# A change to a kernel

A Trainium2 kernel in raw Bass. Each change is traced through the code before it is run; then its result is given, and at the end why.

## The inputs

From the reference program:

~~~python
D_MODEL = 1024
BATCH = 1
SEQ = 256
DEPTH = 2
N_EVEN = (DEPTH + 1) // 2
N_ODD = DEPTH // 2
NORM_EPS = 1e-6
HEAD_DIM = 64
ROPE_DIM = HEAD_DIM // 4
ROPE_THETA = 500000.0
MASK_NEG = -1e30
RWKV_HEADS = 8
RWKV_WIDTH = RWKV_HEADS * HEAD_DIM
RWKV_DECAY_RANK = 32
RWKV_A_RANK = 32
RWKV_GATE_RANK = 96
RWKV_GN_EPS = 64e-5
RWKV_COLS = 3 * RWKV_WIDTH + RWKV_DECAY_RANK + RWKV_A_RANK + RWKV_GATE_RANK
RWKV_SPLITS = [RWKV_WIDTH, 2 * RWKV_WIDTH, 3 * RWKV_WIDTH, 3 * RWKV_WIDTH + RWKV_DECAY_RANK, 3 * RWKV_WIDTH + RWKV_DECAY_RANK + RWKV_A_RANK]
NSA_Q_HEADS = 8
NSA_KV_HEADS = 2
NSA_GROUP = NSA_Q_HEADS // NSA_KV_HEADS
NSA_WIDTH = NSA_Q_HEADS * HEAD_DIM
NSA_KV_WIDTH = NSA_KV_HEADS * HEAD_DIM
NSA_COLS = NSA_WIDTH + 6 * NSA_KV_WIDTH + 3 * NSA_Q_HEADS
NSA_SPLITS = [NSA_WIDTH + i * NSA_KV_WIDTH for i in range(7)]
CMP_BLOCK = 32
CMP_STRIDE = 16
CMP_HIDDEN = 2 * HEAD_DIM
SLC_BLOCK = 64
SLC_TOPN = 16
SLC_Q_CHUNK = 64
WINDOW = 512
WIN_BLOCK = 128
~~~

The reference program's inputs, by name, type and shape:

~~~text
x: float32 [1, 256, 1024]
norm_mix: float32 [2, 1024]
norm_ffn: float32 [2, 1024]
norm_final: float32 [1024]
hyb_w_in: float32 [1, 1024, 3000]
hyb_w_out: float32 [1, 1024, 1024]
rwkv_mu: float32 [1, 1696]
rwkv_w0: float32 [1, 512]
rwkv_w_up: float32 [1, 32, 512]
rwkv_a0: float32 [1, 512]
rwkv_a_up: float32 [1, 32, 512]
rwkv_g_up: float32 [1, 96, 512]
rwkv_k_k: float32 [1, 512]
rwkv_k_a: float32 [1, 512]
rwkv_r_k: float32 [1, 8, 64]
rwkv_gn_w: float32 [1, 512]
rwkv_gn_b: float32 [1, 512]
nsa_pe_k: float32 [1, 32, 64]
nsa_w1_k: float32 [1, 2048, 128]
nsa_b1_k: float32 [1, 128]
nsa_w2_k: float32 [1, 128, 64]
nsa_pe_v: float32 [1, 32, 64]
nsa_w1_v: float32 [1, 2048, 128]
nsa_b1_v: float32 [1, 128]
nsa_w2_v: float32 [1, 128, 64]
ssm_w_in: float32 [1, 1024, 5152]
ssm_conv_w: float32 [1, 4, 3072]
ssm_conv_b: float32 [1, 3072]
ssm_dt_bias: float32 [1, 32]
ssm_a_log: float32 [1, 32]
ssm_d: float32 [1, 32]
ssm_norm_w: float32 [1, 2048]
ssm_w_out: float32 [1, 2048, 1024]
moe_wg: float32 [2, 1024, 4]
moe_bg: float32 [2, 4]
moe_we: float32 [2, 1024, 32]
moe_be: float32 [2, 32]
moe_w_gate: float32 [2, 32, 1024, 512]
moe_w_up: float32 [2, 32, 1024, 512]
moe_w_down: float32 [2, 32, 512, 1024]
~~~

## The kernel

This version passes the check below. Parts that the changes do not touch are left out, as marked.

~~~python
import math
import numpy as np
import concourse.bass as bass
from concourse import mybir
from contextlib import ExitStack
F32 = mybir.dt.float32
F32R = mybir.dt.float32r
U32 = mybir.dt.uint32
I32 = mybir.dt.int32
ALU = mybir.AluOpType
ACT = mybir.ActivationFunctionType
AX = mybir.AxisListType
P = 128
D = 1024
SEQ = 256
HALVES = SEQ // P
KD = D // P
BANK = 512
NEG = -1e30
HEADS, HD = 8, 64
RW = HEADS * HD
W_RANK, A_RANK, G_RANK = 32, 32, 96
RWKV_COLS = 3 * RW + W_RANK + A_RANK + G_RANK
KV = 2
GQ = HEADS // KV
# ... lines 26 to 29 left out
NCMP, CBLK, CSTR = 15, 32, 16
# ... lines 31 to 33 left out
GROUPS = 4
# ... lines 35 to 39 left out
CAP, CAP_S = 64, 32
# ... lines 41 to 44 left out
FIXED = -(-NSLOT // CHUNKS)
BIG = 10
OVER = FIXED + 16
OVER_RING = 2
FIRST_KEY = 16384.0
def columns(spec):
    at, out = 0, {}
    for name, n in spec:
        out[name] = (at, n)
# ... lines 54 to 66 stand in the diff
                       ("ssm_d", DI // P), ("ssm_norm", DI // P),
                       ("rb0", 1), ("rb1", 1)])
ROWS, NROWS = columns([("mix0", D), ("ffn0", D), ("mix1", D), ("ffn1", D), ("final", D), ("gn_w", RW),
                       ("gn_b", RW), ("dt_bias", MH), ("a_log", MH)])
def shape_tables():
    c = np.zeros((P, NCONST), np.float32)
    def put(name, v):
        at, n = CONST[name]
        c[:, at:at + n] = v.reshape(P, n)
    i = np.arange(P)
    put("ident", np.eye(P))
    put("before", (i[:, None] < i[None, :]).astype(np.float32))
    put("upto", (i[:, None] <= i[None, :]).astype(np.float32))
    put("ones", np.ones((P, P)))
    head = np.arange(HEADS)
    put("headones", (i[:, None] // HD == np.arange(2)[None, :]).astype(np.float32))
    put("headsum", np.stack([head[None, :] == 2 * m + i[:, None] // HD for m in range(4)], 1).astype(np.float32))
    spread = np.zeros((P, 4, P), np.float32)
    for m in range(4):
        spread[:HEADS, m, :] = head[:, None] == 2 * m + i[None, :] // HD
    put("headspread", spread)
    loc, pos = i[:, None] % CHK, np.arange(CHK)
    put("ident64", (loc == pos[None, :]).astype(np.float32))
    put("strict_upto", np.concatenate([loc < pos[None, :], loc <= pos[None, :]], 1).astype(np.float32))
    put("slots", np.tile(np.arange(P) % CAP, (P, 1)))
    put("slots_s", np.tile(np.arange(P) % CAP_S, (P, 1)))
    e = np.arange(EXPERTS)
    put("key", np.tile(np.maximum(FIXED - e, 0) * FIRST_KEY - e, (P, 1)))
    put("scankeep", np.tile((np.arange(SEQ) % CHK != 0), (P, 1)))
    put("causal", np.concatenate([np.zeros((P, P)), np.where(i[None, :] <= i[:, None], 0, NEG)], 1))
    tok = i[:, None] + P * np.arange(HALVES)[None, :]
    end = np.arange(NCMP) * CSTR + CBLK - 1
    put("cmpok", (end[None, None, :] <= tok[:, :, None]).astype(np.float32))
    inv = np.power(np.float32(500000.0), -np.arange(ROPE_HALF, dtype=np.float32) * np.float32(2.0 / 16))
    ang = tok[:, :, None].astype(np.float32) * inv
    put("cos", np.cos(ang)), put("sin", np.sin(ang))
    cang = np.zeros((P, ROPE_HALF), np.float32)
    cang[:NCMP] = end[:, None].astype(np.float32) * inv
    put("ccos", np.cos(cang)), put("csin", np.sin(cang))
# ... lines 106 to 111 stand in the diff
    def __init__(self, key, new):
        self.key, self.n, self.new = key, 0, new
    def one(self, mark=None):
        self.n += 1
        if mark is not None:
            assert mark not in self.new, mark
            self.new[mark] = (self.key, self.n)
        return 1
def build(nc, a, known, new):
    ctx = ExitStack()
    sem = lambda name: ctx.enter_context(nc.semaphore(name))
    pe_done, act_done, dve_done, pool_done = sem("pe_done"), sem("act_done"), sem("dve_done"), sem("pool_done")
    sems = {"pe": pe_done, "act": act_done, "dve": dve_done, "pool": pool_done}
    E = {k: Count(k, new) for k in sems}
    PE, AC, DV, PO = E["pe"], E["act"], E["dve"], E["pool"]
    def at(*mark):
        who, n = known.get(mark, ("pe", 1))
        return sems[who], n
# ... lines 130 to 132 left out
    bank = [ctx.enter_context(nc.psum_tensor(f"bank{i}", [P, BANK], F32)) for i in range(4)]
# ... lines 134 to 137 left out
    def C(name, rows=P):
        o, n = CONST[name]
        return cst[0:rows, o:o + n] if o < SHARED else cst_hyb[0:rows, o - SHARED:o - SHARED + n]
    def FT(name, rows=P):
        o, n = FEAT[name]
        return feat[0:rows, o:o + n]
    def row_src(name):
        o, n = ROWS[name]
        return a["rows"][0:1, o:o + n].to_broadcast([P, n])
    turn = {"n": {}, "at": {}, "last": [None] * 8}
    def take(pe, *job, pool=tuple(range(8))):
        n = turn["n"].get(pool, 0)
        turn["n"][pool] = n + 1
        b = pool[n % len(pool)]
        if turn["last"][b] is not None:
            pe.wait_ge(*at("read", *turn["last"][b]))
        turn["last"][b] = job
        new[("bank",) + job] = ("pe", b)
        return bank[b]
    def bank_of(*job):
        return bank[known.get(("bank",) + job, ("pe", 0))[1]]
# ... lines 159 to 172 left out
    def norm_act(act, tag, junk, ss, std):
        from_sums = tag in ("mix1", "final")
        for t in (1, 0) if from_sums else (0, 1):
# ... lines 176 to 181 left out
            nc.scalar.activation(std[:, t:t + 1], ss[:, t:t + 1], ACT.Sqrt, scale=1.0 / D, bias=eps_n[:, 0:1]).then_inc(
                act_done, AC.one(("std", tag, t)))
    def norm_dve(dve, tag, std, rstd, hg, turns=True):
# ... lines 185 to 194 left out
        for t in range(HALVES):
# ... lines 196 to 200 left out
            if turns:
                nc.vector.tensor_scalar(diag[:, t, :], C("ident"), rstd[:, t:t + 1], None, ALU.mult).then_inc(
# ... lines 203 to 215 left out
    def turn_act(act, tag, dst, tiles):
        for t in range(HALVES):
            for q in range(tiles // 4):
                act.wait_ge(*at("turn", tag, t, q))
                nc.scalar.copy(dst[:, 4 * q:4 * q + 4, t * P:(t + 1) * P],
                               bank_of("turn", tag, t, q)[:, :].rearrange("p (k t) -> p k t", k=4)).then_inc(
                    act_done, AC.one(("read", "turn", tag, t, q)))
    s_ld = {n: sem("ld_" + n) for n in ("x", "small", "gain", "w0", "w1", "w2", "par", "nsaw", "wj", "out", "rw", "ident")}
# ... lines 224 to 248 left out
    ux = Area(AREA)("ux", [P, HALVES, KD, P])
# ... lines 250 to 253 left out
    hg_, uT_ = hg_("hg", [P, HALVES, D]), uT_("uT", [P, KD, SEQ])
# ... lines 255 to 272 left out
    wdt = Area(moe.at)("wdt", [P, KD, MH])
    sel = moe("sel", [P, HALVES, 2, CAP])
    gain = Area(moe.at + 4 * 2 * KD * CAP_S)("gain", [P, D])
    xg = moe("xg", [P, 2, KD, CAP])
    selw = moe("selw", [P, HALVES, 2, P])
    selT = moe("selT", [P, 2, SEQ])
    rw = Area(moe.at)("rw", [P, KD, LW])
# ... lines 280 to 303 left out
    def chunk_at(n):
        s, i = divmod(n, CHUNKS)
# ... lines 306 to 321 left out
    def main_piece(layer, s, c):
        n = unit_of(s, c)
        landed, count = LANDED[layer, n]
        return n % NSLOT, raw_main[landed], count
    hyb = Area(AREA)
    R4 = lambda name: hyb(name, [P, 4, SEQ])
    nsac = hyb("nsac", [P, HALVES, 4 * HD])
    zlo, lo3 = hyb("zlo", [P, 2, SEQ + 1]), hyb("lo3", [P, 2, SEQ])
# ... lines 330 to 336 stand in the diff
    par = hyb("par", [P, 4 * RW])
    hyb_fed = int((hyb.at - 2 * 4 * RW - AREA) // SLOT_BYTES)
    rn = hyb("rn", [HEADS, SEQ])
    rkw = hyb("rkw", [P, 4, 2])
    qT = hyb("qT", [P, 4, SEQ])
    kT = hyb("kT", [P, 2, KV, SEQ])
    cmpv = hyb("cmpv", [NCMP, KV, HD])
    kcT = hyb("kcT", [P, KV, NCMP])
    cpen = hyb("cpen", [P, HALVES, NCMP])
    pc = hyb("pc", [P, 2, HALVES, 4, NCMP])
# ... lines 347 to 362 left out
    zz = hyb("zz", [P, 12, SEQ])
    gate = hyb("gate", [P, HALVES, RW])
    uT = hyb("uT", [P, KD, SEQ])
    qk = hyb("qk", [P, HALVES, 2 * HEADS, HD])
    bon = hyb("bon", [P, HALVES, HEADS])
    st8 = hyb("st8", [P, HALVES, HEADS])
    hyb_half = hyb.slots()
    mixr = hyb("mixr", [P, HALVES, RW])
# ... lines 371 to 376 stand in the diff
    w1 = front[:, :].rearrange("p (l m) -> p l m", m=P)
    ar = front[:, 0:2 * D].rearrange("p (c x s) -> p c x s", c=4, x=2)
    vt = front[:, 2 * D:3 * D].rearrange("p (t d) -> p t d", t=HALVES)
    kt = front[:, 3 * D:4 * D].rearrange("p (t d) -> p t d", t=HALVES)
    pre = flat(uT[:, 0:4, :], "k", "t").rearrange("p (t d) -> p t d", t=HALVES)
    SL = HALVES * HEADS
    ring_ = flat(wr[:, :, :, :], "g", "k", "n")
    akr, xr_, wu = (ring_[:, 2 * D * i:2 * D * (i + 1)].rearrange("p (n x s) -> p n x s", n=SL, x=2) for i in range(3))
# ... lines 385 to 394 left out
    S = dd[:, :, :].rearrange("p j (c s) -> p j c s", c=4)
# ... lines 396 to 400 left out
    pcT = flat(mixr[0:NCMP, :, :], "t", "d").rearrange("p (n s) -> p n s", s=P)
# ... lines 402 to 412 left out
    UNITS = [(t, br, g) for t in range(HALVES) for br in range(2) for g in range(KV)]
# ... lines 414 to 417 left out
    at64 = lambda q: slice(CHK * q, CHK * q + CHK)
    head = lambda e, c: slice((2 * c + e) * HD, (2 * c + e + 1) * HD)
    chunk = lambda t, q: slice(t * P + CHK * q, t * P + CHK * (q + 1))
    tok = lambda t: slice(t * P, (t + 1) * P)
    with nc.Block(name="hyb", no_gpsimd_drain=True) as block:
        @block.sync
        def _(sp):
# ... lines 425 to 443 left out
            for x, n in enumerate("kv"):
                load(sp, "nsaw", w1[HD * x:HD * x + HD, :, :], a["nsa_w1_" + n][0].rearrange("(l d) m -> d l m", d=HD))
# ... lines 446 to 464 left out
        def _(dve):
# ... lines 466 to 471 left out
            def shifted(g, j):
# ... lines 473 to 476 left out
                for c in (c0, c0 + 1):
                    go(V.scalar_tensor_tensor(out=zz[:, c, :], in0=zz[:, c, :], scalar=FT("mu")[:, c:c + 1],
                                              in1=z[:, c, 1:SEQ + 1], op0=ALU.mult, op1=ALU.add), "zz", c)
            def shifted_lo(i, n, mu):
                dve.wait_ge(*at("read", "lo", i))
                did(V.tensor_tensor(lo3[0:n, i, :], zlo[0:n, i, 0:SEQ], zlo[0:n, i, 1:SEQ + 1], ALU.subtract))
                go(V.scalar_tensor_tensor(out=lo3[0:n, i, :], in0=lo3[0:n, i, :], scalar=FT(mu, n),
# ... lines 484 to 491 left out
            def scores(i):
# ... lines 493 to 496 left out
                mask = C("causal")[:, P:2 * P] if t == 0 else C("causal")
# ... lines 498 to 516 left out
            def compressed_turned(t):
                if t:
                    dve.wait_ge(*at("oc", 0))
                for e in range(2):
                    dve.wait_ge(*at("pcT", t, e))
                    go(V.tensor_copy(pcT[:, 4 * e:4 * e + 4, :],
                                     bank_of("pcT", t, e)[0:NCMP, :].rearrange("p (n s) -> p n s", n=4)),
                       "read", "pcT", t, e)
            nc.vector.memset(eps_n[:, 0:1], 1e-6)
            nc.vector.memset(eps_n[:, 1:2], GN_EPS)
# ... lines 527 to 532 stand in the diff
            norm_dve(dve, "mix0", std, rstd, u)
            dve.wait_ge(s_ld["small"], 48)
            ok = C("cmpok").rearrange("p (t n) -> p t n", t=HALVES)
            go(V.tensor_scalar(cpen[:, :, :], ok, 1.0, 1e30, ALU.subtract, ALU.mult))
            did(V.tensor_tensor(rkw[:, :, :], rep(C("headones"), 4), rep(FT("r_k"), 2, 2), ALU.mult), "rkw")
            dve.wait_ge(*at("read", "nsa", 1, 1))
            trig = [rep(C(n).rearrange("p (t d) -> p t d", t=HALVES), 2 * HEADS, 2) for n in ("cos", "sin")]
            rope(qk[:, :, :, :], *trig,
                 [rp[:, i].rearrange("p t (n d) -> p t n d", d=ROPE_HALF) for i in range(4)], "rope")
            dve.wait_ge(s_ld["nsaw"], 16 * 6)
            dve.wait_ge(*at("read", "cT"))
            for g in range(KV):
                for half in range(2):
                    go(V.tensor_tensor(blk[:, 16 * half:16 * half + 16, g * NCMP:(g + 1) * NCMP],
                                       cT[:, g, 16 * half:16 * half + 16 * NCMP].rearrange("d (n b) -> d b n", b=16),
                                       rep(pe_[:, 16 * half:16 * half + 16], NCMP, 2), ALU.add), "blk", g, half)
# ... lines 549 to 551 left out
            for x in range(2):
                dve.wait_ge(*at("hsg", x))
                go(V.tensor_tensor(hid[:, x, :], hid[:, x, :], hsg[:, x, :], ALU.mult), "hid", x)
            shifted(NK, 1)
            dve.wait_ge(dve_done, DV.n)
            go(V.tensor_tensor(kk[:, :, :], k4, rep(FT("k_k"), SEQ, 2), ALU.mult))
            dve.wait_ge(*at("cmp"))
            go(V.tensor_copy(cmpk[:, :, :, :], rep(bank_of("cmp")[0:NCMP, 0:2 * HD].rearrange(
                "p (g d) -> p g d", g=KV), 2, 2)))
            did(V.tensor_copy(cmpv[:, :, :], bank_of("cmp")[0:NCMP, 2 * HD:4 * HD].rearrange("p (g d) -> p g d", g=KV)),
                "read", "cmp")
            ctrig = [rep(C(n, NCMP), 2 * KV) for n in ("ccos", "csin")]
            rope(cmpk[:, :, :, :].rearrange("p g x d -> p (g x) d"), *ctrig,
                 [crp[:, i, :].rearrange("p (n d) -> p n d", d=ROPE_HALF) for i in range(4)], "crope")
            for c in range(4):
                dve.wait_ge(*at("dcy", c))
                go(V.tensor_tensor_scan(cum[:, c, :], C("scankeep"), dcy[:, c, :], 0.0, ALU.mult, ALU.add))
# ... lines 569 to 573 left out
            go(V.tensor_copy(kcT[:, :, :], bank_of("kcT")[:, 0:KV * NCMP].rearrange("p (g n) -> p g n", g=KV)),
# ... lines 575 to 577 left out
            did(V.scalar_tensor_tensor(out=kp[:, :, :], in0=amt[:, :, :], scalar=-1.0, in1=rep(FT("k_a"), SEQ, 2),
# ... lines 579 to 585 left out
            for e in range(2):
                dve.wait_ge(*at("sc", e))
                for t in range(HALVES):
                    go(V.scalar_tensor_tensor(out=pc[:, e, t], in0=bank_of("sc", e)[
                        :, 4 * NCMP * t:4 * NCMP * (t + 1)].rearrange("p (m c) -> p m c", m=4), scalar=SCALE,
# ... lines 591 to 594 left out
            go(V.tensor_tensor(pcs, pcs, rep(cmx[:, :], NCMP, 2), ALU.subtract), "cexp_in")
# ... lines 596 to 610 left out
            go(V.tensor_copy(scl[:, :, :], dd[:, :, :].rearrange("p c (j s) -> p c j s", s=CHK)[:, :, :, CHK - 1]),
# ... lines 612 to 621 left out
            did(V.tensor_tensor(pcs, pcs, rep(cmx[:, :], NCMP, 2), ALU.mult))
# ... lines 623 to 628 left out
            lev0, levT = C("lev0"), C("levT").rearrange("p (l s) -> p l s", s=CHK)
            pair = C("strict_upto").rearrange("p (x s) -> p x s", x=2)
            for e in range(2):
                dve.wait_ge(*at("nn", e))
                go(V.tensor_tensor(split(tri)[:, :, e],
                                   bank_of("nn", e)[:, :].rearrange("p (t c s) -> p t c s", t=HALVES, c=4),
                                   rep(rep(lev0, 4), HALVES), ALU.mult), "read", "nn", e)
            dve.wait_ge(dve_done, DV.n)
            go(V.tensor_tensor(tri, tri, rep(C("ident64"), SL), ALU.add), "tri0")
# ... lines 638 to 646 left out
            go(V.tensor_tensor(lv[:, 1], nrb[:, :, 0, :], rep(levT[:, 1], SL), ALU.mult), "lvl", 1)
            did(V.tensor_tensor(triT, nrb[:, :, 0, :], rep(levT[:, 0], SL), ALU.mult))
            go(V.tensor_tensor(triT, triT, rep(C("ident64"), SL), ALU.add), "triT0")
# ... lines 650 to 656 left out
            def masked(l):
                if l > 1:
                    dve.wait_ge(*at("prod", l - 1, 1))
                go(V.tensor_tensor(lv[:, (l + 1) % 2], nrb[:, :, 0, :], rep(levT[:, l + 1], SL), ALU.mult),
                   "lvl", l + 1)
            def grown(l):
                for g in range(2):
                    for name, dst in (("dT", tri), ("dTT", triT)):
# ... lines 665 to 668 left out
                        go(V.tensor_tensor(sl, bank_of(name, l, g)[:, :].rearrange("p (c s) -> p c s", s=CHK), sl,
# ... lines 670 to 712 left out
            new[("read", "g", 0)] = new[("S", 1)]
            def maps(j):
                dve.wait_ge(*at("qm", j))
                both = bank_of("qm", j)[:, :].rearrange("p (c x s) -> p c x s", c=4, x=2)
                if j < NCHK - 1:
                    go(V.tensor_tensor(mt[:, j - 1], both[:, :, 1, :], rep(C("ident64"), 4), ALU.add), "mt", j)
                go(V.tensor_tensor(qt[:, j], both[:, :, 0, :], ar[:, :, 1, CHK * j:CHK * (j + 1)], ALU.add), "qt", j)
                new[("read", "qm", j)] = ("dve", DV.n)
# ... lines 721 to 725 left out
                did(V.tensor_tensor(S[:, j + 1], gs[:, j - 1], rep(scl[:, :, j], HD, 2), ALU.mult), "S", j + 1)
# ... lines 727 to 733 left out
            for t in range(HALVES):
                rows = slice(0, P) if t else slice(CHK, P)
                dve.wait_ge(*at("read", "y", t))
                for e in range(2):
                    dve.wait_ge(*at("qs", t, e))
                    go(V.tensor_tensor(byhead(mixr[rows, t, :])[:, e], byhead(mixr[rows, t, :])[:, e],
                                       bank_of("qs", t, e)[rows, 0:256].rearrange("p (c i) -> p c i", c=4),
# ... lines 741 to 759 left out
        def _(act):
# ... lines 761 to 764 left out
            A.copy(junk[:, 0:1], h[:, 0, 0:1]).then_inc(act_done, AC.one())
            new[("h", "mix0", 0)] = new[("h", "mix0", 1)] = ("act", AC.n)
            norm_act(act, "mix0", junk, ss, std)
            turn_act(act, "mix0", uT, KD)
            def columns_read(g, j):
                act.wait_ge(*at("feat", g, j))
                A.copy(z[:, 4 * g + 2 * j:4 * g + 2 * j + 2, 1:SEQ + 1],
                       bank_of("feat", g, j)[:, :].rearrange("p (c t) -> p c t", c=2)).then_inc(
                    act_done, AC.one(("read", "feat", g, j)))
            def exps(i):
                t, br, g = UNITS[i]
                act.wait_ge(*at("nmx", i))
                for n in range(GQ):
                    s = pr[:, i % 2, n, 0:P * (t + 1)]
                    A.activation(s, s, ACT.Exp, bias=nmx[:, i, n:n + 1], accum_out=den[:, i, n:n + 1]).then_inc(
                        act_done, AC.one())
                new[("exp", i)] = ("act", AC.n)
            def weights_read(i):
                for q in range(UNITS[i][0] + 1):
# ... lines 784 to 786 left out
                    A.copy(pT[:, i % 2, 4 * q:4 * q + 4, :], bank_of("ptT", i, q)[:, :].rearrange(
                        "p (n s) -> p n s", n=4)).then_inc(act_done, AC.one(("read", "ptT", i, q)))
            for t in range(HALVES):
                act.wait_ge(*at("nsa", 0, t))
                A.copy(qk[:, t, 0:HEADS, :], bank_of("nsa", 0, t)[:, :].rearrange("p (n d) -> p n d", d=HD)).then_inc(
                    act_done, AC.one(("read", "nsa", 0, t)))
            for t in range(HALVES):
                act.wait_ge(*at("nsa", 1, t))
                b = bank_of("nsa", 1, t)
                A.copy(qk[:, t, HEADS:2 * HEADS, :].rearrange("p (n x) d -> p n x d", x=2),
                       rep(b[:, 0:4 * HD].rearrange("p (n d) -> p n d", d=HD), 2, 2)).then_inc(act_done, AC.one())
                A.copy(nsac[:, t, :], b[:, 4 * HD:8 * HD]).then_inc(act_done, AC.one(("read", "nsa", 1, t)))
            for t in range(HALVES):
                act.wait_ge(*at("nsa", 2, t))
                A.copy(nsav[:, t, :], bank_of("nsa", 2, t)[:, 0:VG]).then_inc(act_done, AC.one(("read", "nsa", 2, t)))
            act.wait_ge(*at("cT"))
            A.copy(cT[:, :, :], bank_of("cT")[:, :].rearrange("p (g t) -> p g t", g=KV)).then_inc(
                act_done, AC.one(("read", "cT")))
            for i, (c0, n) in enumerate(LO):
                act.wait_ge(*at("lo", i))
                A.copy(zlo[0:n, i, 1:SEQ + 1], bank_of("lo", i)[0:n, 0:SEQ]).then_inc(
                    act_done, AC.one(("read", "lo", i)))
            for j in range(2):
                act.wait_ge(*at("qT", j))
                A.copy(qT[:, 2 * j:2 * j + 2, :], bank_of("qT", j)[:, :].rearrange("p (n t) -> p n t", n=2)).then_inc(
                    act_done, AC.one(("read", "qT", j)))
            for br in range(2):
                act.wait_ge(*at("kT", br))
                A.copy(kT[:, br, :, :], bank_of("kT", br)[:, :].rearrange("p (n t) -> p n t", n=2)).then_inc(
                    act_done, AC.one(("read", "kT", br)))
            act.wait_ge(*at("zlo", 0))
            A.activation(lo3[0:W_RANK, 0, :], lo3[0:W_RANK, 0, :], ACT.Tanh).then_inc(act_done, AC.one(("tanh",)))
            act.wait_ge(*at("zlo", 1))
            A.activation(lo3[0:G_RANK, 1, :], lo3[0:G_RANK, 1, :], ACT.Sigmoid).then_inc(act_done,
                                                                                      AC.one(("sgate",)))
# ... lines 822 to 834 stand in the diff
                i = A.activation(kk2[:, c, :], k4[:, c, :], ACT.Square, scale=FT("k_k")[:, c:c + 1])
            i.then_inc(act_done, AC.one(("kk2",)))
            for name, dst, bias in (("wup", dcy, "w0"), ("aup", amt, "a0")):
                for j in range(2):
                    act.wait_ge(*at(name, j))
                    for c in (2 * j, 2 * j + 1):
                        A.activation(dst[:, c, :], bank_of(name, j)[:, (c % 2) * SEQ:(c % 2 + 1) * SEQ], ACT.Sigmoid,
                                     bias=FT(bias)[:, c:c + 1]).then_inc(
                            act_done, AC.one(("dcy" if dst is dcy else "amt", c)))
                    new[("read", name, j)] = ("act", AC.n)
# ... lines 845 to 853 left out
            for t in range(HALVES):
                act.wait_ge(*at("gup", t))
                A.copy(gate[:, t, :], bank_of("gup", t)[:, :]).then_inc(act_done, AC.one(("read", "gup", t)))
# ... lines 857 to 863 left out
            def attention_read(t):
                act.wait_ge(*at("attended", 2 * t + 1))
                A.copy(srcn[:, :, tok(t)].rearrange("p (m e) t -> p e m t", e=2),
# ... lines 867 to 869 left out
            def by_slot(name, dst, t):
                act.wait_ge(*at(name, t))
                A.copy(dst[:, slot(t, 0, 0):slot(t, 2, 0), :].rearrange("p (e c) s -> p e c s", e=2),
                       byslot(bank_of(name, t))).then_inc(act_done, AC.one(("read", name, t)))
            def by_token(name, dst, t):
                act.wait_ge(*at(name, t))
                A.copy(dst[:, t, :], bank_of(name, t)[:, :]).then_inc(act_done, AC.one(("read", name, t)))
            def products_read(l):
                for g in range(2):
# ... lines 879 to 881 left out
                    A.copy(prod[:, HEADS * g:HEADS * g + HEADS, :],
                           bank_of("prod", l, g)[:, :].rearrange("p (c s) -> p c s", s=CHK)).then_inc(
                        act_done, AC.one(("read", "prod", l, g)))
            act.wait_ge(*at("bon"))
            A.copy(bon[:, :, :], bank_of("bon")[:, 0:2 * HEADS].rearrange("p (t n) -> p t n", t=2)).then_inc(
# ... lines 887 to 905 left out
            for t in range(HALVES):
                act.wait_ge(*at("akv", t))
                A.copy(xr_[:, slot(t, 0, 0):slot(t, 2, 0), 1, :],
# ... lines 909 to 918 left out
            for t in range(HALVES):
                act.wait_ge(*at("wu", t, 0))
                A.copy(wu[:, slot(t, 0, 0):slot(t, 0, 4), :, :],
# ... lines 922 to 924 left out
            for j in range(1, NCHK - 1):
                act.wait_ge(*at("g", j))
                A.copy(gs[:, j - 1], bank_of("g", j)[:, 0:256].rearrange("p (c i) -> p c i", c=4)).then_inc(
# ... lines 928 to 932 left out
            for t in range(HALVES):
                act.wait_ge(*at("gnsum", t))
                A.activation(st8[:, t, :], st8[:, t, :], ACT.Sqrt, scale=1.0 / HD, bias=eps_n[:, 1:2]).then_inc(
                    act_done, AC.one(("gnsqrt", t)))
            for t in range(HALVES):
                act.wait_ge(*at("turnr", t))
                A.copy(srcr[:, :, tok(t)], bank_of("turnr", t)[:, :].rearrange("p (k t) -> p k t", k=4)).then_inc(
                    act_done, AC.one(("read", "turnr", t)))
        @block.tensor
        def _(pe):
            T = nc.tensor
            left, right = (0, 1, 2, 3), (4, 5, 6, 7)
            inner, held = (0, 1, 2), (3,)
            ident = C("ident")
# ... lines 947 to 949 left out
            def by_tokens(g, n):
                w = weights(g)
                for t in range(HALVES):
                    b = take(pe, "nsa", g, t, pool=left)
                    for k in range(KD):
                        i = T.matmul(b[:, 0:n], uT[:, k, tok(t)], w[:, k, 0:n], start=(k == 0), stop=(k == KD - 1))
                    i.then_inc(pe_done, PE.one(("nsa", g, t)))
            def by_channels(g, kind, j):
                w = weights(g)
                b = take(pe, "feat", kind, j, pool=left)
                for c in range(2):
                    for k in range(KD):
                        i = T.matmul(b[:, c * SEQ:(c + 1) * SEQ], w[:, k, (2 * j + c) * P:(2 * j + c + 1) * P],
                                     uT[:, k, :], start=(k == 0), stop=(k == KD - 1))
                i.then_inc(pe_done, PE.one(("feat", kind, j)))
                if j:
                    new[("group", g)] = ("pe", PE.n)
# ... lines 967 to 971 left out
            turn_pe(pe, "mix0", u, KD)
# ... lines 973 to 976 left out
            new[("group", 0)] = ("pe", PE.n)
            by_tokens(1, 512)
            new[("group", 1)] = ("pe", PE.n)
            by_tokens(2, VG)
            pe.wait_ge(*at("read", "nsa", 1, 1))
            turned(("cT",), [nsac[:, t, tok(g)] for g in range(KV) for t in range(HALVES)], left)
            for x, (o, m) in enumerate(LO):
                b = take(pe, "lo", x, pool=left)
                for k in range(KD):
                    i = T.matmul(b[0:m, 0:SEQ], wr[:, 0, k, o:o + m], uT[:, k, :], start=(k == 0), stop=(k == KD - 1))
                i.then_inc(pe_done, PE.one(("lo", x)))
            new[("group", 2)] = ("pe", PE.n)
            pe.wait_ge(*at("rope"))
            two = lambda t, n: flat(qk[:, t, n:n + 2, :], "n", "d")
            for j in range(2):
                turned(("qT", j), [two(t, 4 * j + 2 * m) for m in range(2) for t in range(HALVES)], left)
            for br in range(2):
# ... lines 994 to 1012 stand in the diff
            pe.wait_ge(*at("tanh"))
            for x, name in enumerate(("wup", "aup")):
                lo = slice(W_RANK * x, W_RANK * (x + 1))
                for j in range(2):
                    b = take(pe, name, j, pool=right)
                    for c in (2 * j, 2 * j + 1):
                        i = T.matmul(b[:, (c % 2) * SEQ:(c % 2 + 1) * SEQ], par[lo, c * P:(c + 1) * P], lo3[lo, 0, :],
                                     start=True, stop=True)
                    i.then_inc(pe_done, PE.one((name, j)))
            pe.wait_ge(*at("hid", 1))
            b = take(pe, "cmp", pool=left)
            for x in range(2):
                for g in range(KV):
                    i = T.matmul(b[0:NCMP, (2 * x + g) * HD:(2 * x + g + 1) * HD],
                                 hid[:, x, g * NCMP:(g + 1) * NCMP], w2[:, x, :], start=True, stop=True)
# ... lines 1028 to 1030 left out
            for c in range(4):
                i = T.matmul(b[0:HEADS, 0:SEQ], C("headsum")[:, HEADS * c:HEADS * c + HEADS], kk2[:, c, :],
# ... lines 1033 to 1035 left out
            b = take(pe, "kcT", pool=left)
            for g in range(KV):
                i = T.transpose(b[:, g * NCMP:(g + 1) * NCMP], flat(cmpk[:, g, :, :], "x", "d"),
                                ident[0:NCMP, 0:NCMP])
            i.then_inc(pe_done, PE.one(("kcT",)))
            by_channels(4, NR, 0)
            def scores(i):
                t, br, g = UNITS[i]
                w = P * (t + 1)
                bs = [take(pe, "s", i, e, pool=left if i < 2 else inner) for e in range(2)]
                for m in range(2):
                    for e in range(2):
                        o = T.matmul(bs[e][:, m * w:(m + 1) * w], qT[at64(e), 2 * g + m, tok(t)],
# ... lines 1049 to 1051 left out
            def weights_turned(i):
                pe.wait_ge(*at("weighted", i))
                for q in range(UNITS[i][0] + 1):
                    turned(("ptT", i, q), [pr[:, i % 2, n, tok(q)] for n in range(GQ)], inner if i else left)
            out = {}
            def attended(pair):
                t, br, _ = UNITS[2 * pair]
                for g in range(KV):
# ... lines 1060 to 1062 left out
                for q in range(t + 1):
                    for g in range(KV):
                        v0 = br * KV * HD + g * HD
# ... lines 1066 to 1069 left out
            def compressed_turned(t):
                for e in range(2):
                    pe.wait_ge(*at("pc", e))
                    b = take(pe, "pcT", t, e, pool=inner)
                    for m in range(4):
                        i = T.transpose(b[0:NCMP, m * P:(m + 1) * P], pc[:, e, t, m, :], ident)
                    i.then_inc(pe_done, PE.one(("pcT", t, e)))
            def compressed_out(t):
                pe.wait_ge(*at("read", "pcT", t, 1))
                weights = pcT.rearrange("p (e m) s -> p e m s", e=2)
                for g in range(KV):
# ... lines 1081 to 1086 left out
            bs = [take(pe, "sc", e, pool=left) for e in range(2)]
            for t in range(HALVES):
                for m in range(4):
                    for e in range(2):
                        i = T.matmul(bs[e][:, (4 * t + m) * NCMP:(4 * t + m + 1) * NCMP], qT[at64(e), m, tok(t)],
# ... lines 1092 to 1101 left out
            for j in range(2):
                b = take(pe, "rnb", j, pool=right)
                for c in (2 * j, 2 * j + 1):
                    i = T.matmul(b[:, (c % 2) * SEQ:(c % 2 + 1) * SEQ], C("headspread", HEADS)[:, c * P:(c + 1) * P],
# ... lines 1106 to 1109 left out
            def against(name, left_):
                for t in range(HALVES):
                    bs = [take(pe, name, t, e, pool=right) for e in range(2)]
                    for c in range(4):
                        for e in range(2):
                            for q in range(2):
                                i = T.matmul(bs[e][at64(q), 2 * c * CHK:2 * (c + 1) * CHK].rearrange(
# ... lines 1117 to 1121 left out
            bs = [take(pe, "nn", e, pool=right) for e in range(2)]
            for t in range(HALVES):
                for c in range(4):
                    for e in range(2):
                        for q in range(2):
                            i = T.matmul(bs[e][at64(q), (t * 4 + c) * CHK:(t * 4 + c + 1) * CHK],
# ... lines 1128 to 1147 left out
            def squares(b, g, left_, right_):
                for s in range(HEADS):
                    for q in range(2):
                        i = T.matmul(b[at64(q), s * CHK:(s + 1) * CHK], left_[at64(q), HEADS * g + s, :],
# ... lines 1152 to 1217 left out
            for t in range(HALVES):
                pe.wait_ge(*at("read", "dTT", LAST, t))
                for e in range(2):
                    b = take(pe, "wu", t, e, pool=right)
                    for c in range(4):
                        for q in range(2):
                            i = T.matmul(b[at64(q), 2 * c * CHK:2 * (c + 1) * CHK], triT[at64(q), slot(t, e, c), :],
# ... lines 1225 to 1236 left out
            def queries(j):
                t, q = j // 2, j % 2
                b = take(pe, "qm", j, pool=right)
                for c in range(4):
                    for e in range(2):
                        i = T.matmul(b[at64(e), 2 * c * CHK:2 * (c + 1) * CHK], wu[at64(q), slot(t, e, c), 0, :],
# ... lines 1243 to 1255 left out
            def carried(j, bs, last):
                q = j % 2
                for c in range(4):
                    for e in range(2):
                        i = T.matmul(bs[e][at64(q), c * HD:(c + 1) * HD], qt[at64(e), j, c, :], S[at64(e), j, c, :],
# ... lines 1261 to 1263 left out
            def step(j):
# ... lines 1265 to 1286 left out
            step(1)
# ... lines 1288 to 1290 left out
            step(2)
# ... lines 1292 to 1297 left out
            js = [[take(pe, "join", "hyb", t, c, pool=left) for c in range(2)] for t in range(HALVES)]
# ... lines 1299 to 1332 left out
    def experts(layer, then):
        tag = f"ffn{layer}"
        new[("h", tag, 0)] = new[("h", tag, 1)] = ("dve", DV.n)
        ids = C("slots")[:, 0:EXPERTS]
# ... lines 1337 to 1341 left out
        def router_act(act):
# ... lines 1343 to 1345 left out
            turn_act(act, tag, uT_, KD)
            act.wait_ge(*at("logits", tag))
            S.activation(lgT[:, :], bank_of("logits", tag)[:, 0:SEQ], ACT.Identity, bias=FT(f"rb{layer}")).then_inc(
                act_done, AC.one(("read", "logits", tag)))
            act.wait_ge(*at("de", tag))
            for t in range(HALVES):
                S.activation(gex[:, t, :], bank_of("folded", tag)[:, t * LG:t * LG + EG], ACT.Exp, bias=ngm[:, t:t + 1],
# ... lines 1353 to 1355 left out
        def router_pe(pe):
            T = nc.tensor
            for t in range(HALVES):
                pe.wait_ge(*at("h", tag, t))
                for n in range(2):
                    i = T.matmul(bank[ACC[2 * t + n]][:, :], C("ident"), h[:, t, n * BANK:(n + 1) * BANK], start=True,
                                 stop=False)
            i.then_inc(pe_done, PE.one(("opened", tag)))
            turn_pe(pe, tag, hg_, KD, pool=FREE)
# ... lines 1365 to 1367 left out
            for k in range(KD):
                lo = LW * (k % 2)
                i = T.matmul(b[lo:lo + LW, 0:SEQ], rw[:, k, :], uT_[:, k, :], start=(k < 2), stop=(k >= KD - 2))
            i.then_inc(pe_done, PE.one(("logits", tag)))
            pe.wait_ge(*at("read", "logits", tag))
            b = take(pe, "folded", tag, pool=(TURN_BANK,))
            for t in range(HALVES):
                i = T.matmul(b[:, t * LG:(t + 1) * LG], lgT[:, t * P:(t + 1) * P], C("ident64")[:, 0:LG], start=True,
                             stop=True)
            i.then_inc(pe_done, PE.one(("folded", tag)))
            for j in range(3):
                T.matmul(bank[GU_BANK][:, :], C("ident"), cst[:, 0:BANK], start=True, stop=True)
            pe.wait_ge(*at("hit", tag))
            b = take(pe, "rank", tag, pool=(SIDE_BANK,))
            T.matmul(b[:, 0:HALVES * EXPERTS], C("before"), hit[:, :, :], start=True, stop=False)
            T.matmul(b[:, EXPERTS:2 * EXPERTS], C("ones"), hit[:, 0, :], start=False, stop=True).then_inc(
                pe_done, PE.one(("rank", tag)))
            b = take(pe, "count", tag, pool=(Y_BANK,))
            for t in range(HALVES):
                i = T.matmul(b[:, 0:EXPERTS], C("ones"), hit[:, t, :], start=(t == 0), stop=(t == HALVES - 1))
            i.then_inc(pe_done, PE.one(("count", tag)))
        def router_dve(dve):
# ... lines 1390 to 1397 left out
            for t in range(HALVES):
                go(V.tensor_scalar(ux[:, t], hg_[:, t, :].rearrange("p (q k) -> p k q", k=KD), rstd_[:, t:t + 1], None,
                                   ALU.mult), "uhi", tag, t)
            dve.wait_ge(*at("folded", tag))
            lg = bank_of("folded", tag)[:, 0:HALVES * LG].rearrange("p (t c) -> p t c", t=HALVES)
# ... lines 1403 to 1445 left out
        def counts_dve(dve):
# ... lines 1447 to 1452 left out
            did(V.scalar_tensor_tensor(out=key[:, 0, :], in0=counted, scalar=float(EXPERTS), in1=C("key"), op0=ALU.mult,
                                       op1=ALU.add))
            did(V.tensor_copy(count[:, :], counted))
        xg_s = flat(xg[:, :, :, :], "x", "k", "s")[:, 0:2 * KD * CAP_S].rearrange("p (x k s) -> p x k s", x=2, k=KD)
# ... lines 1457 to 1496 left out
        def act_pass(act, ps, b0, p0, plan, opens=False):
# ... lines 1498 to 1517 left out
            def run(t):
                small, next_small, first, last = pair_of(plan, t)
                n, to = (CAP_S, sg_s) if small else (CAP, sg[:, :, :])
                for odd in range(2):
                    e = t * 2 + odd
                    act.wait_ge(S["used"], USES * (b0 + e) + 2)
                    nc.scalar.copy(gus[:, :, :], bank[GU_BANK][:, :].rearrange("p (q j) -> p j q", j=4)).then_inc(
# ... lines 1525 to 1891 left out
    with nc.Block(name="ssm", no_gpsimd_drain=True) as block:
# ... lines 1893 to 2015 left out
                go(V.tensor_copy(h[:, t, :], sums[:, t, :]), "read", "sums", t)
# ... lines 2017 to 2099 left out
        def _(act):
# ... lines 2101 to 2108 left out
            def conv_silu(h):
                G, j = XJ[h]
                for c in (4 * G + 2 * j, 4 * G + 2 * j + 1):
                    act.wait_ge(*at("conv", c))
                    A.activation(xc(c), xc(c), ACT.Silu, bias=FT("conv_b")[:, c:c + 1]).then_inc(
                        act_done, AC.one(("xc", c)))
            def tokens_read(g):
                for t in range(HALVES):
# ... lines 2117 to 2119 left out
                    A.copy(xt[:, g % 2, t, :], bank_of("xt", g, t)[:, :]).then_inc(
# ... lines 2121 to 2134 left out
            def root(g):
# ... lines 2136 to 2138 left out
                A.activation(rs[:, :], bank_of("sum", g)[:, 0:SEQ], ACT.Sqrt, scale=1.0 / BANK,
                             bias=eps_n[:, 2:3]).then_inc(act_done, AC.one(("ysqrt", g)))
# ... lines 2141 to 2148 left out
            A.activation(dtv[:, :, :], dtv[:, :, :], ACT.Ln, bias=1.0).then_inc(act_done, AC.one(("ln1p",)))
# ... lines 2150 to 2211 left out
        def _(pe):
# ... lines 2213 to 2247 left out
            def total(g):
                parts = 1 if g < GROUPS - 1 else 4
                pe.wait_ge(*at("added" if parts == 1 else "square", g))
# ... lines 2251 to 2278 left out
            T.matmul(b[:, MH:2 * MH], C("upto"), ad[:, 1, :], start=False, stop=True).then_inc(
# ... lines 2280 to 2372 left out
def kernel(**inputs):
# ... lines 2374 to 2378 left out
    rows = _np.zeros((1, NROWS), _np.float32)
# ... lines 2380 to 2403 left out
    part = lambda at, n: _np.arange(RWKV_COLS + at, RWKV_COLS + at + n)
# ... lines 2405 to 2416 left out
        at, _ = FEAT[f"rb{i}"]
# ... lines 2418 to 2420 left out
    for last in (False, True):
# ... lines 2422 to 2425 left out
        new = {}
# ... lines 2427 to 2430 left out
~~~

## The check

Each version is built for the chip and then run in the instruction-level simulator with its race detector on. The run must end, and the outputs must be finite and agree with the reference within bounds. A version can fail by a data race, a semaphore race, a deadlock, NaN or inf, wrong values, a read of memory that it has not written, or a refusal by the build. The simulator fills memory that was never written with NaN and refuses most reads of bytes that still belong to an earlier tile.

## Change 1, to the kernel above

~~~diff
--- before.py
+++ after.py
@@ -54,13 +54,14 @@
         at += n
     return out, at
 CHK = 64
+BLK = 32
 NCHK = SEQ // CHK
 LEVELS = range(1, 6)
 CONST, NCONST = columns([("ident", 128), ("before", 128), ("upto", 128), ("ones", 128),
                          ("ident64", CHK), ("slots", 128), ("slots_s", 128), ("key", 32),
                          ("headones", 2), ("headsum", 32), ("headspread", 512), ("scankeep", 256), ("strict_upto", 2 * CHK),
                          ("causal", 256), ("cmpok", 30), ("cos", 16), ("sin", 16), ("ccos", 8), ("csin", 8),
-                         ("lev0", CHK), ("levT", 6 * CHK)])
+                         ("lev0", CHK), ("levT", 6 * CHK), ("fold", BLK)])
 SHARED = CONST["headones"][0]
 FEAT, NFEAT = columns([("mu", 12), ("mu_wa", 1), ("mu_g", 1), ("w0", 4), ("a0", 4), ("k_k", 4),
                        ("k_a", 4), ("r_k", 4), ("b1_k", 1), ("b1_v", 1), ("conv_w", 4 * NXT), ("conv_b", NXT),
@@ -106,6 +107,7 @@
     lev = np.stack([(loc >> (l + 1) == pos[None, :] >> (l + 1)) & (loc >> l & 1 == 1)
                     & (pos[None, :] >> l & 1 == 0) for l in range(6)], 1).astype(np.float32)
     put("lev0", lev[:, 0])
+    put("fold", (i[:, None] % BLK == np.arange(BLK)[None, :]).astype(np.float32))
     put("levT", np.tile(lev[:CHK].transpose(2, 1, 0), (2, 1, 1)))
     return c
 class Count:
@@ -330,7 +332,7 @@
     cT = hyb("cT", [P, KV, SEQ])
     w2 = hyb("w2", [P, 2, HD])
     pe_ = hyb("pe_", [P, CBLK])
-    blk = hyb("blk", [P, CBLK, KV * NCMP])
+    blk = hyb("blk", [P, CBLK, BLK])
     hid, hsg = hyb("hid", [P, 2, KV * NCMP]), hyb("hsg", [P, 2, KV * NCMP])
     cmpk = hyb("cmpk", [NCMP, KV, 2, HD])
     crp = hyb("crp", [NCMP, 4, 2 * KV * ROPE_HALF])
@@ -371,6 +373,7 @@
     amt, dcy = R4("amt"), R4("dcy")
     wr = hyb("wr", [P, 2, KD, BANK])
     cst_hyb = hyb("cst_hyb", [P, NCONST - SHARED])
+    hid4 = hyb("hid4", [P, 2, P])
     flat = lambda ap, *dims: ap.rearrange("p " + " ".join(dims) + " -> p (" + " ".join(dims) + ")")
     u = front[:, 0:2 * D].rearrange("p (t d) -> p t d", t=HALVES)
     junk = front[:, 3 * D:4 * D]
@@ -527,6 +530,7 @@
             nc.vector.memset(eps_n[:, 2:3], 1e-5)
             nc.vector.memset(eps_n[:, 3:4], 0.0)
             nc.vector.memset(z[:, :, 0:1], 0.0)
+            nc.vector.memset(blk[:, :, KV * NCMP:BLK], 0.0)
             nc.vector.memset(zlo[:, :, 0:1], 0.0).then_inc(dve_done, DV.one(("consts",)))
             dve.wait_ge(s_ld["ident"], 16)
             dve.wait_ge(s_ld["x"], 16)
@@ -822,13 +826,17 @@
             A.activation(gts[:, :, :], nsav[:, :, 4 * HD:4 * HD + 24], ACT.Sigmoid).then_inc(act_done,
                                                                                           AC.one(("gates",)))
             columns_read(NK, 0)
+            act.wait_ge(*at("hid", "parts"))
+            for x in range(2):
+                A.copy(hid4[:, x, :], bank_of("hid", "part", x)[:, 0:P]).then_inc(
+                    act_done, AC.one(("read", "hid", "part", x)))
             for x, n in enumerate("kv"):
                 act.wait_ge(*at("hid", "mm", x))
-                A.activation(hsg[:, x, :], bank_of("hid", "mm", x)[:, 0:KV * NCMP], ACT.Sigmoid,
-                             bias=FT("b1_" + n)).then_inc(act_done, AC.one())
-                A.activation(hid[:, x, :], bank_of("hid", "mm", x)[:, 0:KV * NCMP], ACT.Identity,
-                             bias=FT("b1_" + n)).then_inc(act_done, AC.one(("hsg", x)))
-                new[("read", "hid", "mm", x)] = ("act", AC.n)
+                folded = bank_of("hid", "mm")[:, BLK * x:BLK * x + KV * NCMP]
+                A.activation(hsg[:, x, :], folded, ACT.Sigmoid, bias=FT("b1_" + n)).then_inc(act_done, AC.one())
+                A.activation(hid[:, x, :], folded, ACT.Identity, bias=FT("b1_" + n)).then_inc(
+                    act_done, AC.one(("hsg", x)))
+            new[("read", "hid", "mm")] = ("act", AC.n)
             columns_read(NK, 1)
             act.wait_ge(*at("zz", 7))
             for c in range(4):
@@ -994,19 +1002,25 @@
                 turned(("kT", br), [two(t, HEADS + 4 * br + 2 * g) for g in range(KV) for t in range(HALVES)], left)
             by_channels(3, NK, 0)
             pe.wait_ge(*at("blk", 1, 1))
-            bs = [take(pe, "hid", "mm", x, pool=left) for x in range(2)]
+            bs = [take(pe, "hid", "part", x, pool=left) for x in range(2)]
+            for l in range(CBLK):
+                q = slice(BLK * (l % 4), BLK * (l % 4) + BLK)
+                for x in range(2):
+                    rows = slice(HD * x, HD * x + HD)
+                    i = T.matmul(bs[x][q, 0:P], blk[rows, l, :], w1[rows, l, :], start=(l < 4), stop=(l >= CBLK - 4))
+            i.then_inc(pe_done, PE.one(("hid", "parts")))
             w = weights(3)
             b = take(pe, "feat", NK, 1, pool=left)
-            for l in range(CBLK):
-                for x in range(2):
-                    i = T.matmul(bs[x][:, 0:KV * NCMP], w1[HD * x:HD * x + HD, l, :], blk[HD * x:HD * x + HD, l, :],
-                                 start=(l == 0), stop=(l == CBLK - 1))
-                    if l == CBLK - 1:
-                        i.then_inc(pe_done, PE.one(("hid", "mm", x)))
-                if l % 2:
-                    c, step = divmod(l // 2, KD)
-                    i = T.matmul(b[:, c * SEQ:(c + 1) * SEQ], w[:, step, (2 + c) * P:(3 + c) * P], uT[:, step, :],
-                                 start=(step == 0), stop=(step == KD - 1))
+            for c in range(2):
+                for k in range(KD):
+                    i = T.matmul(b[:, c * SEQ:(c + 1) * SEQ], w[:, k, (2 + c) * P:(3 + c) * P], uT[:, k, :],
+                                 start=(k == 0), stop=(k == KD - 1))
+                if c == 0:
+                    pe.wait_ge(*at("read", "hid", "part", 1))
+                    f = take(pe, "hid", "mm", pool=left)
+                    for x in range(2):
+                        T.matmul(f[:, BLK * x:BLK * x + BLK], hid4[:, x, :], C("fold"), start=True,
+                                 stop=True).then_inc(pe_done, PE.one(("hid", "mm", x)))
             i.then_inc(pe_done, PE.one(("feat", NK, 1)))
             new[("group", 3)] = ("pe", PE.n)
             pe.wait_ge(*got("par"))
~~~

### Trace

1. The hunks in order.
- Constants: `BLK = 32`, and a new table `("fold", BLK)` at the end of CONST. `NCONST - SHARED` grows by 32 columns.
- `put("fold", ...)`: row p holds a one at column p % 32.
- `blk` goes from [P, 32, 30] to [P, 32, 32].
- `hid4` is a new [P, 2, P] SBUF tile.
- DVE: a memset of `blk[:, :, 30:32]`.
- ACT: waits for `("hid","parts")`, makes two copies into `hid4`, then reads both x from one bank, `("hid","mm")`, at columns 32x to 32x+30. There is one read mark in place of two.
- PE: partial sums in two `left` banks by quadrant, one extra `left` bank for the fold, and a straight loop for feat NK 1.

2. Does the partial sum compute the right thing? `T.matmul(bs[x][q, 0:P], blk[rows, l, :], w1[rows, l, :], ...)` has K=64, 32 stationary columns and 128 moving columns, so the output is [32, 128].
- l=0 gives q = 0:32, l=1 gives 32:64, l=3 gives 96:128, l=17 gives 32:64, and l=31 gives 96:128.
- Each quadrant therefore gets eight values of l, for instance 0, 4, ..., 28 for the first.
- The output starts are 0/32/64/96 and the row starts are 0/64. The Trainium skill's TensorE page allows these.

3. Do the start flags destroy a neighbour's sum? Four groups are open in one bank. `start=(l < 4)` fires at l=0..3, once per quadrant. The Trainium skill's PSUM page states that first_mm clears the bank only over the quadrants written, so l=1 leaves quadrant 0's bits alone. The stop at l>=28 also falls once per quadrant. The sums hold.

4. Do different row tiles meet in one bank? x=0 uses rows 0:64 and bank bs[0]; x=1 uses rows 64:128 and bs[1]. Each bank sees a single row tile, so the PSUM warning about two row tiles in one bank does not apply. The two takes are consecutive in a four-bank rotation, so the banks differ.

5. The fold: `T.matmul(f[:, BLK * x:BLK * x + BLK], hid4[:, x, :], C("fold"), ...)`. Output [m, n] is the sum over p of hid4[p, x, m] times (p % 32 == n). That adds the four quadrants for block n and gives [128, 32]. Columns 0:30 are g*15+n, as `hid` expects. The old product had the same orientation, hidden unit on partitions, so the bias `FT("b1_" + n)` stays per partition.

6. Who writes blk columns 30:32 before PE reads them? The new memset is first on DVE, followed by the memset that increments `consts`. The blk adds write columns 0:15 and 15:30, and PE waits for `("blk", 1, 1)`, a later count of the same strict-FIFO engine. `blk` and `front` are separately named tiles; whether lines 347 to 362 place anything over blk is left out. Even a wrong value there would reach only output columns 30 and 31, which `folded` skips.

7. Is `fold` loaded when PE reads it? It lies past SHARED, in `cst_hyb`. DVE waits `s_ld["small"], 48` and then reads `cmpok` from the same tile before making blk. PE's wait on blk therefore follows that landing, provided the load covers the whole tile. The load's lines are left out.

8. Is hid4 ordered? ACT waits on `("hid","parts")`, attached to l=31, x=1. TensorE matmuls complete in program order, so both banks are finished. Copy 0 and copy 1 then increment under `("read","hid","part",x)`. PE waits for x=1, which on ACT's FIFO covers both. The names agree with the take jobs.

9. Can the extra take block? Count `left` jobs from the first printed ones: nsa 0..5, cT 6, lo 7,8, qT 9,10, kT 11,12, feat NK 0 at 13, parts 14,15, feat NK 1 at 16, mm at 17. Hidden earlier takes shift all of them alike.
- mm takes the bank of job 13, whose read is `columns_read(NK, 0)`. ACT does that before waiting for parts.
- feat NK 1 reuses kT 1, also read earlier.
- cmp then reuses part 0, and kcT part 1, if nothing hidden intervenes.
- ACT's order is NK 0, parts, mm 0, mm 1, NK 1. PE's is parts, half of NK 1, mm, the rest. No cycle appears.
- Later, the rotation against `inner` and `held` is shifted by one bank. Those call orders are left out and cannot be closed.

10. May mm be issued while feat NK 1 is half done? f is job 17 and b is job 16, so the banks differ. The c=0 columns have stopped, and c=1 opens at columns 256:512 of b. Its start clears bits but no data, so c=0 stays.

11. Inside bank f, the two fold matmuls are both start=True and stop=True. The second clears the first's bits and nothing accumulates afterwards, so the values survive. When does ACT begin to read? Suppose the x=0 matmul takes pe_done to N. It carries `PE.one(("hid", "mm", 0))`, and the x=1 matmul follows immediately and gives N+1. ACT executes `act.wait_ge(*at("hid", "mm", x))` with x=0, which passes at N. It then reads f[:, 0:30] twice, Sigmoid and Identity.

12. What keeps PE's x=1 write to f[:, 32:64] away from those reads? PE has no wait between the two matmuls, and ACT's wait for N+1 comes only after both x=0 activations. The columns are disjoint, but bank and all four quadrants are the same. The PSUM page says that a TensorE write and a ScalarE read of one bank and quadrant collide whatever the address, with an error and mostly wrong read data. Before the change, x=0 and x=1 had separate banks, so the early increment was harmless. Merging them into `take(pe, "hid", "mm", pool=left)` removed that separation. The pair is unordered on every schedule.

13. Does the rest of ACT's order repair it? The second iteration's wait at N+1 protects only the x=1 reads. The single mark `("read","hid","mm")`, set after both, protects only the bank's next owner. Neither orders x=1's write against x=0's reads.

14. Space: blk adds 256 bytes, cst_hyb 128 and hid4 1024, 1408 bytes per partition in all. The total cannot be formed, and `hyb_fed` and `hyb.slots()` follow from sizes left out. The growth is small.

15. Weighing: the arithmetic, quadrants, names and first reads come out right. The hidden rotation and the space remain modest risks. The definite fault is the shared fold bank, written by PE for x=1 while ACT is free to read x=0. The forecast is a PSUM bank conflict reported as a data race; the main doubt is whether the detector judges by bank or by bytes.

Verdict before the run: it fails with a data race (chance of passing: 27 in 100).

### Result

The version failed with a data race.

~~~text
PsumBankConflict: PSUM bank conflict (core 0): Activation READ(bank1) and the earlier PE WRITE(bank1) both use PSUM bank 5, partitions 0-31, and nothing orders them: the earlier instruction is PE instruction #190 and engine Activation is only synchronized with PE instructions through #189.
Prior Instruction I-1123 :  PE Matmult out=[dt.float32@bank1_set+32:[[512, 128], [1, 32]]] in=[dt.float32@cst_hyb_145_set+1712:[[1744, 128], [1, 32]], dt.float32@hid4_146_set+128:[[256, 128], [1, 128]]] start_tensor_calc=True stop_tensor_calc=True tile_size=(128, 128) tile_position=(0, 0)  update:S[pe_done]++1
Current Instruction I-706 : ACT Activation wait:S[pe_done]>=20 out=[dt.float32@hsg_105_set:[[60, 128], [1, 30]]] in=[dt.float32@bank1_set:[[512, 128], [1, 30]], dt.float32@feat_set+34:[[190, 128], [1, 1]], 1, 0] func=ActivationFunctionType.Sigmoid  update:S[act_done]++1
~~~

## Trying a fix

Step 12 found this: I-706 is the x=0 Sigmoid, synchronized only through PE #189, and I-1123, PE #190, is the x=1 fold into the same bank1. ACT must wait for `("hid", "mm", 1)` before either read; the shared bank and both folds can stay.

~~~diff
--- before.py
+++ after.py
@@ -832,5 +832,5 @@
                     act_done, AC.one(("read", "hid", "part", x)))
             for x, n in enumerate("kv"):
-                act.wait_ge(*at("hid", "mm", x))
+                act.wait_ge(*at("hid", "mm", 1))
                 folded = bank_of("hid", "mm")[:, BLK * x:BLK * x + KV * NCMP]
                 A.activation(hsg[:, x, :], folded, ACT.Sigmoid, bias=FT("b1_" + n)).then_inc(act_done, AC.one())
~~~

The x=1 mark is the increment of the second fold, so both writes precede every activation on `folded`. PE issues that fold without waiting for an ACT read of the bank, so the later wait adds no cycle. No count, mark or tile size changes. What remains is what the first fault may have hidden: the `left` rotation shifted by one take, and the space after `hid4`. Both rest on left-out lines, so a pass is likely but not sure. Chance of passing: 72 in 100.

The patched version passed the check.

The run confirms the cure in the simulator; the patched version was not run on a chip. It gives up the overlap of the x=0 reads with the x=1 fold. The try is too strong in "ACT must wait": separate banks, or a wait on PE for the x=0 reads before the x=1 fold, would also keep the two accesses apart. Neither was run.

"without waiting for an ACT read of the bank" is false as worded: `take` waits for the bank's previous owner's read, by step 9 done earlier in ACT's order. The missing wait is for reads of the fold.

## Why change 1 failed

The deciding rule goes by bank and 32-partition quadrant, not by columns: the Trainium skill's PSUM page states it, and the detector applies it.

On a chip the overlap would raise `PSUM_COLLISION` and mostly give the reader wrong data, by that page; not run there.

The trace in hindsight. Steps 11 and 12 decided it.

Step 6 is false in "The new memset is first on DVE": the printed memsets of `eps_n` and of `z[:, :, 0:1]` come before it. Its conclusion on order stands, since the memset still precedes the `consts` increment and the blk adds. Step 6 is also too strong in "Even a wrong value there would reach only output columns 30 and 31". That holds for finite values only. Columns 30 and 31 of `blk` become rows 30 and 31 of each quadrant of `hid4`, and the fold multiplies those rows by the zeros of `fold` for every other output column. A NaN or an infinity there would turn all 30 columns that `folded` reads into NaN, so the memset is needed.

The result settles the doubt in step 15: the detector judges by bank, not by bytes. The patched version passes with the same extra take, constants and `hid4`, so the simulator met no fault in the hidden rotation, in the load of `fold`, in space or in an overlay on `blk`. Steps 6, 7, 9 and 14 rested on left-out lines for those points.

To carry over. When a change brings accesses of two engines into one PSUM bank and quadrant, check that each such pair is ordered, even where the columns are disjoint.
